# A change to a kernel

A Trainium2 kernel in raw Bass. Each change is traced through the code before it is run; then its result is given, and at the end why.

## The inputs

From the reference program:

~~~python
D_MODEL = 1024
BATCH = 1
SEQ = 1024
DEPTH = 1
DEC_BATCH = 8
DEC_SEQ = 1
PAST_LEN = 2048
PAGE_SIZE = 128
H_A = 4
HD_A = 64
G_B = 4
CHUNK_B = 128
W_B = 256
H_C = 4
HD_C = 64
DILATED_PAIRS = ((128, 1), (512, 4), (2048, 16))
WINDOW_C = 2048
N_BUCKETS = 32
MAX_DIST = 2048
POOL_WINDOWS = (2, 4, 8, 16)
G_D = 4
C_D = 64
POOL_BUF = 15
N_BRANCH = 4
MIX_W = 256
Q_BLOCK = 128
D_IN = 3 * H_A * HD_A + H_A + 2 * W_B + 3 * H_C * HD_C + G_D * C_D
N_EXPERTS = 16
N_GROUPS = 4
TOP_K = 2
D_EXPERT = 256
ALPHA = (2 * DEPTH) ** 0.25
BETA = (8 * DEPTH) ** -0.25
LN_EPS = 1e-5
NEG_INF = -1e30
kernel_name = 'hybrid_fox_gmlp_dilated_pool_moe_step'
~~~

The reference program's inputs, by name, type and shape:

~~~text
x_prompt: float32 [1, 1024, 1024]
x_sample: float32 [8, 1, 1024]
cache_k_a: float32 [1, 160, 128, 4, 64]
cache_v_a: float32 [1, 160, 128, 4, 64]
cache_logf_a: float32 [1, 160, 128, 4]
state_k_c: float32 [1, 8, 2048, 4, 64]
state_v_c: float32 [1, 8, 2048, 4, 64]
state_pool_d: float32 [1, 8, 15, 256]
page_table: int32 [8, 16]
w_in: float32 [1, 1024, 2308]
b_forget: float32 [1, 4]
sgu_ln_g: float32 [1, 256]
sgu_ln_b: float32 [1, 256]
w_spatial: float32 [1, 4, 128, 128]
b_spatial: float32 [1, 4, 128]
t5_table: float32 [32, 4]
w_pool: float32 [1, 4, 64, 64]
pool_scale: float32 [1, 256]
w_gate: float32 [1, 1024, 4096]
b_gate: float32 [1, 4, 1024]
w_branch: float32 [1, 4, 256, 1024]
w_out: float32 [1, 1024, 1024]
ln1_g: float32 [1, 1024]
ln1_b: float32 [1, 1024]
w_router: float32 [1024, 16]
b_router: float32 [16]
w1: float32 [1, 16, 1024, 256]
w3: float32 [1, 16, 1024, 256]
w2: float32 [1, 16, 256, 1024]
ln2_g: float32 [1, 1024]
ln2_b: float32 [1, 1024]
~~~

## The kernel

This version passes the check below. Parts that the changes do not touch are left out, as marked.

~~~python
import math
from contextlib import ExitStack
import numpy as np
import concourse.bass as bass
from concourse import mybir
F32 = mybir.dt.float32
F32R = mybir.dt.float32r
I32 = mybir.dt.int32
U32 = mybir.dt.uint32
ALU = mybir.AluOpType
ACT = mybir.ActivationFunctionType
AX = mybir.AxisListType
P = 128
D = 1024
KD = D // P
SEQ = 1024
NT = SEQ // P
NB = 8
TOK = SEQ + NB
# ... lines 20 to 22 left out
H = 4
HD = 64
W = 256
NE = 16
NG = 4
FE = 256
# ... lines 29 to 31 left out
SCALE = HD ** -0.5
# ... lines 33 to 37 left out
TBW = SEQ + P
WM = D + W
# ... lines 40 to 49 left out
def build(nc, a):
    ctx = ExitStack()
    with ctx:
        names = [0]
        BASE = 16512
        def at(off, shape, dt=F32):
            names[0] += 1
# ... lines 57 to 68 stand in the diff
            if name not in sems:
                sems[name] = ctx.enter_context(nc.semaphore(name))
            return sems[name]
        def N(name, count):
            return GOES_ON[name][1] + count
        TOKB = KD * TOK * 4
        XT, OT, MT, RING = 0, TOKB, 2 * TOKB, 3 * TOKB
        RINGB = TOKB + 8192
        QK = RING + RINGB
        VR = QK + 16384
        PD = VR + 8192
        BI = PD + 8192
        TMP = BI + 16384
        xT = at(XT, [P, KD, TOK])
# ... lines 83 to 94 stand in the diff
        tb = at(BI, [P, H, SEQ])
# ... lines 96 to 99 left out
        s_nat = at(TMP, [P, SW])
# ... lines 101 to 108 stand in the diff
        fa = at(o, [P, NT + 1, H]); o += 144
        faz = at(o, [P, NT + 1, H]); o += 144
# ... lines 111 to 113 left out
        lpre = at(o, [P, NT, H]); o += 128
        st6 = at(o, [P, 2, 6]); o += 48
        mv = at(o, [P, NT + 1, 2]); o += 80
# ... lines 117 to 125 stand in the diff
        o = MT
# ... lines 127 to 133 stand in the diff
        sC = pC[:, 0:NB * 4 * H].rearrange("p (b r h) -> p b r h", b=NB, h=H)
# ... lines 135 to 146 left out
        ltot = at(o, [P, 32]); o += 128
# ... lines 148 to 150 left out
        ones_neg = at(o, [P, P]); o += 512
# ... lines 152 to 157 stand in the diff
        t5 = at(OT + 25088, [NBUCK + 1, H])
        bands = at(PSB, [P, 4, 3, P])
# ... lines 160 to 163 left out
        ps = ctx.enter_context(nc.psum_tensor("ps", [P, 8, 512], F32))
        def pj_index(chunk, t):
# ... lines 166 to 185 stand in the diff
        SLOTS_A = {i: ["top", "spread", "total"][i:i + 1] if i < 3 else [i - 3] for i in range(18)}
# ... lines 187 to 198 stand in the diff
        WORDER = RORDER
        BATCHES = ((0, 4), (4, 7), (7, 9))
        DX = D + 4
# ... lines 202 to 213 left out
        FREE = QK + 28672
# ... lines 215 to 223 left out
        hT = at(QK + 24576, [P, 2, 2, P])
        gt = at(QK + 26624, [P, 4, 2])
        hs = at(FREE + 16384, [P, 2, FE])
# ... lines 227 to 230 left out
        zeros = at(PSB + 4 * WM + 512, [P, DX // 2])
# ... lines 232 to 235 left out
        for nm, shape, dt in (("before", [P, P], F32), ("ones2", [P, P], F32), ("valid", [P, 9], F32), ("tileno", [P, OVER], F32),
                              ("brow", [P, 16], F32), ("first", [P, 16], F32), ("base", [P, 16], F32), ("token", [P, 9], F32)):
# ... lines 238 to 253 left out
        for nm, shape, dt in (("gsc", [P, 9, 4], F32), ("gin", [P, 9, 4], F32), ("gsum", [P, 9], F32), ("grec", [P, 9], F32), ("g0", [P, 9], F32), ("top", [P, 9], F32),
                              ("pre", [P, 10, 16], F32), ("nt", [P, 16], F32), ("inc", [P, 2, 16], F32), ("so", [P, 16], F32),
                              ("slotf", [P, 2, 9], F32), ("slotS", [P, 9, 2], U32), ("slotO", [P, 9, 2], U32),
                              ("unused", [P, OVER], F32), ("to", [P, 8], U32), ("te", [P, OVER], F32), ("first_e", [P, OVER], F32), ("tei", [P, 2 * OVER], I32)):
# ... lines 258 to 289 left out
            for nm in ("before", "valid", "tileno", "first", "base", "token"):
# ... lines 291 to 393 left out
        def emit_pe2(pe, mm, tr):
            def mm3(out, hi, lo, mhi, mlo, start, stop):
                mm(out, hi, mhi, start=start, stop=False)
                mm(out, hi, mlo, start=False, stop=False)
                return mm(out, lo, mhi, start=False, stop=stop)
# ... lines 399 to 404 stand in the diff
                        hi, lo = wH[u], wL[:, u, :]
# ... lines 406 to 529 left out
        def emit_act2(act):
# ... lines 531 to 563 left out
            def scores(b):
                s0, s1 = BATCHES[b]
                act.wait_ge(S("lg"), s1)
                act.wait_ge(S("zeroed"), 2)
                for s in range(s0, s1):
                    r = rows(WORDER[s])
                    if r < P:
                        act.activation(rt["s"][0:r, s, :], ps[0:r, 6 + b % 2, s * NE:(s + 1) * NE], ACT.Sigmoid)
                        s0 = s + 1
                act.activation(rt["s"][:, s0:s1, :].rearrange("p t e -> p (t e)"), ps[:, 6 + b % 2, s0 * NE:s1 * NE], ACT.Sigmoid
                               ).then_inc(S("score"), 1)
# ... lines 575 to 637 left out
            for s in range(NT + 1):
# ... lines 639 to 644 left out
                act.activation(junk[0:r, :], z, ACT.Identity, accum_out=f[:, 0:1]).then_inc(S("sums"), 1)
                act.wait_ge(S("sums"), 3 * s + 1)
                act.activation(f[:, 1:2], f[:, 0:1], ACT.Copy, scale=-1.0 / D).then_inc(S("sums"), 1)
                act.wait_ge(S("sums"), 3 * s + 2)
# ... lines 649 to 655 stand in the diff
                dve.tensor_copy(wH[g][:], wg[:, g, 0:WM]).then_inc(S("wsplit"), 1)
# ... lines 657 to 659 left out
            def split_out_weights(k, done):
                raw, hi, lo = (w[:, bass.ds(k, 1), :].rearrange("p a n -> p (a n)") for w in (wo_raw[0], wo_hi[0], wo_lo[0]))
# ... lines 662 to 665 left out
            def merge_weight(i, n, u, last):
                ch = i * 2 + u
                for c in range(3):
# ... lines 669 to 680 left out
                    if c == 1 and not last:
# ... lines 682 to 694 stand in the diff
# ... lines 695 to 699 left out
            dve.sem_inc(S("merged"), 1)
# ... lines 701 to 715 left out
            dve.sem_inc(S("zeroed"), 1)
# ... lines 717 to 836 left out
                link(dve.tensor_tensor(R["so"][:], inc, R["nt"][:], ALU.subtract))
                link(dve.tensor_scalar(R["so"][:], R["so"][:], float(P), float(NE * P - P), ALU.mult, ALU.add))
# ... lines 839 to 868 left out
                dve.tensor_scalar(rt["to"][:, q % 8:q % 8 + 1], xg[:, u, D + 3:D + 4], 0.0 if e < NE else rt["unused"][:, e - NE:e - NE + 1],
                                  4096.0, ALU.add, ALU.add)
# ... lines 871 to 951 left out
        def _(sp):
# ... lines 953 to 1017 left out
            sp.dma_start(lgb[:], a["lf_s"].rearrange("b h -> (b h)").rearrange("(o n) -> o n", o=1)
                         .to_broadcast([P, 32])).then_inc(S("lgb"), 16)
# ... lines 1020 to 1026 stand in the diff
                lo = 64 * (g % 2)
                sp.dma_start(wpb[lo:lo + 64, g // 2, lo:lo + 64], a["w_pool"][g]).then_inc(S("bands"), 16)
            sp.wait_ge(S("sc_free"), 32)
            for h in range(H):
                src = a["tb_dram"][h, P - 1:P - 1 + P * (TBW - 1)].rearrange("(p u) -> p u", u=TBW - 1)[:, 0:SEQ]
                sp.dma_start(tb[:, h, :], src).then_inc(S("tb_in"), 16)
# ... lines 1033 to 1044 left out
        def _(pe):
            mm = nc.tensor.matmul
            def tr(out, in_, n=P):
                return nc.tensor.transpose(out, in_, ident[0:n, 0:n])
            def project(chunk, t):
                n = ORDER.index(chunk)
                cw = CHUNKS[chunk][1]
                j = pj_index(chunk, t)
                pe.wait_ge(S(f"w{n % 2}"), 32 * (n // 2 + 1))
                if n == 0:
                    pe.wait_ge(S("xs") if t == NT else S(f"xq{t // 2}"), 16)
                if j >= 2:
                    pe.wait_ge(S("evicted"), j - 1)
                r = rows(t)
                for k in range(KD):
                    if t == NT:
                        for g in range(4):
                            c = slice(g * cw // 4, (g + 1) * cw // 4)
                            m = mm(ps[32 * g:32 * g + NB, j % 2, 0:cw // 4], xT[:, k, SEQ:TOK], w_ring[:, n % 2, k, c],
                                   start=(k == 0), stop=(k == KD - 1))
                    else:
                        m = mm(ps[:, j % 2, 0:cw], xT[:, k, t * P:(t + 1) * P], w_ring[:, n % 2, k, 0:cw],
                               start=(k == 0), stop=(k == KD - 1))
                m.then_inc(S("proj"), 1)
# ... lines 1069 to 1102 left out
            def qk_transposes(chunk, t, base):
                i = TILE_ORDER.index(t)
                pe.wait_ge(S("evicted"), pj_index(chunk, t) + 1)
                if i >= 3:
                    pe.wait_ge(S(f"qkT_{chunk}"), i - 2)
# ... lines 1108 to 1115 stand in the diff
            for t in TILE_ORDER[1:]:
                project("vfa", t)
# ... lines 1118 to 1126 left out
            for h in range(H):
                for half in range(2):
# ... lines 1129 to 1132 left out
                    for q in range(4):
                        t = half * 4 + q
                        o_ = ps[:, 6 + n % 2, q * P:(q + 1) * P]
                        mm(o_, lf[:, t, h:h + 1].to_broadcast([P, P]), tri_neg[:], start=True, stop=(t == 0))
                        if t:
# ... lines 1138 to 1199 stand in the diff
# ... lines 1200 to 1206 left out
            def values_a(s):
# ... lines 1208 to 1210 left out
                if half == 0 and b >= 2:
                    pe.wait_ge(S("vo"), N("vo", b - 1))
                nr = 8 + half
                for r in range(nr):
                    a_, g = half * 8 + r, r % 4
                    w = (b * 17 + a_) * H
# ... lines 1217 to 1230 stand in the diff
                for b in range(NB):
                    for f in range(2):
                        m = mm(ps[:, bank, 384 + 2 * (NB * f + b):386 + 2 * (NB * f + b)], vo[:, b, f * P:(f + 1) * P], sel[:, 2 * f:2 * f + 2],
                               start=True, stop=True)
                m.then_inc(S("heads"), 1)
            steps = {"top": lambda: top(0), "spread": lambda: spread(0), "total": lambda: total(0),
                     "top_c": lambda: top(1), "spread_c": lambda: spread(1), "total_c": lambda: total(1)}
            def decode_slot(i):
                for step in SLOTS_A[i]:
                    if step in steps:
                        steps[step]()
# ... lines 1242 to 1253 stand in the diff
            qk_transposes("qkc", 7, 0)
            for i, t in enumerate(TILE_ORDER):
# ... lines 1256 to 1258 left out
            pe.wait_ge(S("evicted"), 45)
            for g in range(4):
                if g >= 2:
                    pe.wait_ge(S("dn"), g - 1)
                col = slice(W + 64 * g, W + 64 * g + 64)
# ... lines 1264 to 1287 left out
            def bias_c():
# ... lines 1289 to 1302 stand in the diff
            def evict(chunk, t):
                j = pj_index(chunk, t)
                act.wait_ge(S("proj"), j + 1)
                r = rows(t)
                src = ps[0:r, j % 2, :]
                if t == NT:
# ... lines 1309 to 1312 left out
                    for g in range(4):
                        src = ps[32 * g:32 * g + NB, j % 2, 0:q]
# ... lines 1315 to 1320 left out
                if chunk == "uv":
                    act.activation(uv[0:r, t, :], src, ACT.Gelu_apprx_tanh).then_inc(S("evicted"), 1)
                    return
                i = TILE_ORDER.index(t)
                if chunk in ("qka", "qkc"):
                    if i >= 3:
# ... lines 1327 to 1333 stand in the diff
                        act.wait_ge(S("obT"), NT + 1)
                        act.wait_ge(S("out_vb"), 16)
                    act.copy(va[:, t, :], src[:, 0:W])
# ... lines 1337 to 1343 stand in the diff
                evict("uv", t)
# ... lines 1345 to 1357 left out
            act.activation(fae[:], faz[:], ACT.Exp, scale=-1.0).then_inc(S("softplus"), 1)
            act.wait_ge(S("softplus"), 1)
            act.activation(fal[:], fae[:], ACT.Ln, bias=1.0).then_inc(S("softplus"), 1)
            for t in TILE_ORDER[1:]:
                evict("qka", t)
            def values_out(b):
# ... lines 1364 to 1396 stand in the diff
                        values_out(step // 2)
            attention(0)
            for i, t in enumerate(TILE_ORDER):
                if i == 2:
                    act.wait_ge(S("dsh"), 1)
                    act.activation(sA[:], sA[:], ACT.Exp).then_inc(S("dex"), 1)
# ... lines 1403 to 1416 left out
            act.sem_inc(S("oD"), 1)
# ... lines 1418 to 1420 left out
        def _(dve):
            n_chain = [0]
            def link(ins):
                n_chain[0] += 1
                ins.then_inc(S("dve_chain"), 1)
                dve.wait_ge(S("dve_chain"), n_chain[0])
# ... lines 1427 to 1460 left out
            dve.sem_inc(S("v_done"), 1)
# ... lines 1462 to 1470 left out
            def to_oT(n_branch, sem_in, sem_out):
                for t in range(NT + 1):
                    r = rows(t)
                    dve.wait_ge(S(sem_in), t + 1)
                    dst = oT[:, n_branch, :, t * P:t * P + r] if n_branch is not None else dT[:, :, t * P:t * P + r]
                    dve.tensor_copy(dst, ps[:, 4 + t % 2, 0:2 * P].rearrange("p (f r) -> p f r", f=2)[:, :, 0:r]
# ... lines 1477 to 1483 stand in the diff
                link(dve.tensor_reduce(selfs[0:NB, br, :], sd[0:NB, :].rearrange("p (h d) -> p h d", h=H), AX.X, ALU.add))
                dve.sem_inc(S("self"), 1)
            dve.wait_ge(S("evicted"), pj_index("qka", NT) + 1)
# ... lines 1487 to 1508 left out
                                  AX.X, ALU.add).then_inc(S("ks"), 1)
# ... lines 1510 to 1526 stand in the diff
            fz = fa[:].rearrange("p t h -> p t h")
            link(dve.tensor_tensor(fz, fz, bfb[:].rearrange("p (o h) -> p o h", o=1).to_broadcast([P, NT + 1, H]), ALU.add))
            link(dve.tensor_scalar(faz[:], fa[:], -1.0, None, ALU.mult))
            dve.tensor_tensor(faz[:], faz[:], fa[:], ALU.max).then_inc(S("faz"), 1)
            dve.wait_ge(S("softplus"), 2)
# ... lines 1532 to 1536 left out
            dve.sem_inc(S("lpre"), 1)
# ... lines 1538 to 1544 left out
                dve.tensor_copy(fb[:, n // 2, (n % 2) * 512:(n % 2) * 512 + 512], ps[:, 6 + n % 2, :]).then_inc(S("fb"), 1)
            def decode_out(br, bank):
                dve.wait_ge(S("heads"), N("heads", br + 1))
                for f in range(2):
                    for hh in range(2):
                        src = ps[64 * hh:64 * hh + 64, bank, 384 + 16 * f:400 + 16 * f].rearrange("p (b h) -> p b h", h=2)[:, :, hh]
                        m = dve.tensor_copy(oT[64 * hh:64 * hh + 64, 2 * br, f, SEQ:TOK], src)
# ... lines 1552 to 1605 stand in the diff
            link(dve.memset(wpb[:], 0.0))
            dve.sem_inc(S("wpb0"), 1)
# ... lines 1608 to 1658 left out
            for g in range(4):
                dve.wait_ge(S("band_mm"), 4 + g + 1)
                dve.tensor_copy(vp[:, :, W + 64 * g:W + 64 * g + 64],
                                ps[:, g % 2, :].rearrange("p (t c) -> p t c", t=NT)).then_inc(S("dn"), 1)
# ... lines 1663 to 1674 stand in the diff
                return pool.indirect_dma_start(dst, None, src, bass.IndirectOffsetOnAxis(index, 0)).then_inc(S(sem), 16)
# ... lines 1676 to 1689 left out
            def load_values_c(b):
                v = values_c(b)
                for n, (w, d) in enumerate(DILATED):
                    pool.dma_start(v[:, n, :], a["state_v"][b, PAST - w:PAST:d, :]).then_inc(S(f"vc{b % 4}"), 16)
                pool.dma_start(v[0:1, 3, :], a["s_dram"][b:b + 1, 1284:1284 + W]).then_inc(S(f"vc{b % 4}"), 16)
# ... lines 1695 to 1724 left out
            def key_step_c(b):
                if b + 1 < NB:
                    load_q(NB + b + 1, b + 1, SC["qkc"])
# ... lines 1728 to 1734 stand in the diff
            load_q(NB, 0, SC["qkc"])
            key_step_c(0)
            key_step_c(1)
            for s in range(2, 16):
                pool.wait_ge(S("dv"), s - 1)
                load_values(s)
                if s < NB:
                    pool.wait_ge(S("ks"), 16 + s - 1)
# ... lines 1743 to 1759 stand in the diff
# ... lines 1760 to 1843 left out
    for k, shape in OUTS.items():
        a[k] = nc.dram_tensor(f"out_{k}", shape, F32, kind="ExternalOutput").ap()
    for k, (shape, dt) in SCRATCH.items():
# ... lines 1847 to 1850 left out
~~~

## The check

Each version is built for the chip and then run in the instruction-level simulator with its race detector on. The run must end, and the outputs must be finite and agree with the reference within bounds. A version can fail by a data race, a semaphore race, a deadlock, NaN or inf, wrong values, a read of memory that it has not written, or a refusal by the build. The simulator fills memory that was never written with NaN and refuses most reads of bytes that still belong to an earlier tile.

## Change 1, to the kernel above

~~~diff
--- before.py
+++ after.py
@@ -57,12 +57,12 @@
             return ctx.enter_context(placed(nc, f"b{names[0]}_{off}", shape, dt, BASE + off))
         sems = {}
         GOES_ON = {
-            "hid": ("sc", 64), "h": ("sc_free", 64), "hs": ("ex", 64), "htr": ("pv", 64), "hT": ("evicted", 45),
+            "hid": ("sc", 64), "h": ("sc_free", 64), "hs": ("ex", 64), "htr": ("pv", 16), "hT": ("evicted", 45),
             "xtr": ("proj", 45), "xh": ("pt0", 64), "xl": ("ks", 24), "w13h": ("kq", 24), "w13l": ("dv", 24),
             "dna": ("tb_mm", 13), "down": ("tb_src", 13), "ya": ("obT", 9), "yb": ("dT", 9),
             "kc0": ("kdma0", 128), "kc1": ("kdma1", 128), "self": ("wsp_m", 4), "selfs": ("tbl", 48), "selfd0": ("ident", 16), "selfd1": ("cst", 352),
             "vc0": ("vdma0", 128), "vc1": ("lfg", 128), "vc2": ("vdma1", 256),
-            "vc3": ("qd0", 128), "os": ("softplus", 2), "oh": ("faz", 1), "vo": ("lpre", 1), "heads": ("ltot", 1),
+            "vc3": ("qd0", 128), "os": ("softplus", 2), "x2": ("v_done", 1), "vo": ("lpre", 1), "heads": ("ltot", 1),
         }
         def S(name):
             name = GOES_ON.get(name, (name, 0))[0]
@@ -83,12 +83,9 @@
         oT = at(OT, [P, 4, 2, TOK])
         mT = at(MT, [P, KD, TOK])
         w_ring = at(RING, [P, 2, KD, 512])
-        p_T = at(RING + TOKB, [P, 2, SEQ])
         uv = at(QK, [P, NT + 1, 512])
         qT = at(QK, [P, 2, SEQ])
         kT = at(QK + 8192, [P, 2, SEQ])
-        def q_of(br, h):
-            return qT if h % 2 == 0 else oT[:, 2 * br, :, 0:SEQ]
         va = at(VR, [P, NT, W])
         vp = at(VR, [P, NT, 512])
         fb = at(BI, [P, H, SEQ])
@@ -101,8 +98,7 @@
         o = TMP + SW * 4
         ident = at(o, [P, P]); o += 512
         nat = at(o, [P, 2, 512]); NAT = o; o += 4096
-        o_nat = nat
-        p_sb = at(o, [P, 2, SEQ]); PSB = o; o += 8192
+        PSB = o; o += 8192
         causal = at(o, [P, P]); o += 512
         bsp = at(o, [P, 4]); o += 16
         bfb = at(o, [P, H]); o += 16
@@ -117,9 +113,9 @@
         rs = at(o, [P, NT + 1]); o += 48
         rs2 = at(o, [P, NT + 1]); o += 48
         swb = at(o, [P, 2, 4]); o += 32
-        am = at(o, [P, 4]); o += 16
-        asum = at(o, [P, 4]); o += 16
-        arec = at(o, [P, 4]); o += 16
+        am = at(o, [P, 8]); o += 32
+        asum = at(o, [P, 8]); o += 32
+        arec = at(o, [P, 8]); o += 32
         lgb = at(o, [P, 32]); o += 128
         psc = at(o, [P, 2]); o += 16
         assert BASE + o <= 229368, BASE + o
@@ -127,7 +123,7 @@
         kv = at(o, [P, 2, 9, W]); o += 18432
         vo = at(o, [P, NB, W])
         lfg = at(o, [P, NB, 16, H]); o += 2048
-        lfs = at(o, [P, 2, NB, 16, H]); o += 4096
+        lfs = at(o, [P, 2, NB, 16, H]); LFS = o; o += 4096
         qb = at(o, [P, 2, W]); o += 2048
         pA, pC = at(o, [P, NB * 17 * H + 32]), at(o + 2304, [P, NB * 4 * H + 32]); o += 2304 + 640
         sA = pA[:, 0:NB * 17 * H].rearrange("p (b r h) -> p b r h", b=NB, h=H)
@@ -152,6 +148,12 @@
         selfs = at(o, [P, 2, H]); o += 32
         assert o <= RING, (o, RING)
         kq = [at(OT + (2 + u) * (TOKB // 4), [P, 8, W]) for u in range(2)]
+        halves = [at(PSB, [P, SEQ]), at(PSB + 4096, [P, SEQ])]
+        pbuf = [halves + [at(OT + 2 * (TOKB // 4) + o, [P, SEQ]) for o in (0, 4096)],
+                halves + [at(NAT, [P, SEQ]), at(LFS, [P, SEQ])]]
+        pT_even, pT_odd = at(RING + TOKB, [P, NT, 2 * P]), at(PD, [P, NT, 2 * P])
+        def pT_of(br, hh):
+            return pT_even if hh == 0 else vp[:, :, W:2 * W] if br else pT_odd
         oh_rev = at(OT, [NBUCK + 1, TBW])
         tb_src = at(OT + 4608, [P, 4, TBW])
         oh_dec = at(OT + 23040, [NBUCK + 1, 4, P])
@@ -166,20 +168,9 @@
             return PROJECTED.index((chunk, t))
         VFA_DONE = pj_index("vfa", NT - 1) + 1
         W_FREE = {2: 9, 3: VFA_DONE, 4: 27}
-        items = [(qb_, h) for qb_ in range(NT) for h in range(H)]
-        PT_USES = [[], []]
-        OUT_DONE = []
-        used = [0, 0]
-        for br in range(2):
-            for qt, _h in items:
-                PT_USES[br].append(tuple(used))
-                used[0] += 1
-                used[1] += qt >= 4
-                used[0] += _h == 1 and qt > 0
-            used[0] += 1
-            OUT_DONE.append(used[0])
-        OUT_USES = [[PT_USES[br][4 * (qt + 1) + 1][0] + 1 for qt in range(NT - 1)] + [OUT_DONE[br] - 1] for br in range(2)]
-        PTC = (OUT_DONE[0], len(items) // 2)
+        PAIRS = [(j, hp) for j in range(NT // 2) for hp in range(H // 2)]
+        UNITS = [(2 * j + a_, hp) for j, hp in PAIRS for a_ in range(2)]
+        WIDE = [sum(qt >= 4 for qt, _ in UNITS[:u]) for u in range(2 * len(PAIRS) + 1)]
         VD_A = [16 * (b + 1) * (1 + half) for b in range(NB) for half in range(2)]
         def values_c(b):
             return kv[:, b // 2 % 2, 4 * (b % 2):4 * (b % 2) + 4, :]
@@ -187,12 +178,12 @@
         for i, step in enumerate(("top_c", "spread_c", "total_c")):
             SLOTS_A[13 + i].append(step)
         SLOTS_A[17].append(15)
-        VALUES_C = {3 + 2 * b: b for b in range(NB)}
-        HEADS_C = 22
+        VALUES_C = {1: (0, 1), 2: (2, 3), 4: (4, 5), 5: (6, 7)}
+        HEADS_C = 6
         xH, xL = at(RING, [P, KD, TOK], F32R), at(XT, [P, KD, TOK], F32R)
         oH, oL = at(QK, [P, 4, 2, TOK], F32R), at(OT, [P, 4, 2, TOK], F32R)
         wg, wL = at(BI + 4608, [P, 2, WM + 1]), at(BI + 4608, [P, 2, WM + 1], F32R)
-        wH = [at(RING + TOKB, [P, WM], F32R), at(PSB, [P, WM], F32R)]
+        wH = [at(PSB, [P, WM], F32R), at(RING + TOKB, [P, WM], F32R)]
         assert BI + 4608 + 8 * (WM + 1) <= TMP and 8 * WM // 2 + 512 <= 8192
         sg = at(BI + 256, [P, 2, CH])
         prod = at(BI + 256 + 8 * CH, [P, CH])
@@ -399,6 +390,8 @@
             for n in range(4):
                 if n:
                     pe.wait_ge(S("os"), N("os", n))
+                else:
+                    pe.wait_ge(S("x2"), N("x2", 2 * KD))
                 with pe.Fori(0, KD // 2) as i:
                     for u in range(2):
                         pe.wait_ge(S("wsplit"), i * 4 + (16 * n + 2 * u + 2))
@@ -649,7 +642,7 @@
                 act.activation(junk[0:r, :], z, ACT.Square, bias=f[:, 1:2], accum_out=f[:, 2:3]).then_inc(S("sums"), 1)
                 act.wait_ge(S("sums"), 3 * s + 3)
                 act.activation(f[:, 3:4], f[:, 2:3], ACT.Sqrt, scale=1.0 / D, bias=epsb[0:r, :]).then_inc(S("sd"), 1)
-        def emit_dve2(dve, link):
+        def emit_dve2(dve, link, last_norm):
             dve.sem_inc(S("mp"), 2)
             def split_weights(g, wait, high_done):
                 dve.wait_ge(S(f"wg{g}"), wait)
@@ -682,13 +675,16 @@
                         split_weights(1 - u, i * 16 + 16 * (4 * n + u + 1), i * 4 + (16 * n + 2 * u + 3))
                 dve.sem_inc(S("merge_free"), 1)
             split_weights(0, 16, 1)
+            last_norm()
             dve.wait_ge(S("out_vc"), 16)
-            link(dve.tensor_copy(oH[:, 0], oT[:, 0]))
-            link(dve.tensor_tensor(oL[:, 0], oT[:, 0], oH[:, 0].bitcast(F32), ALU.subtract))
-            dve.sem_inc(S("so"), 1)
-            link(dve.memset(zeros[:], 0.0))
-            dve.sem_inc(S("zeroed"), 1)
+            def split_out(n):
+                link(dve.tensor_copy(oH[:, n], oT[:, n]))
+                return dve.tensor_tensor(oL[:, n], oT[:, n], oH[:, n].bitcast(F32), ALU.subtract)
+            split_out(0).then_inc(S("so"), 1)
+            dve.wait_ge(S("oD"), 1)
             for n in range(4):
+                if n < 3:
+                    split_out(n + 1).then_inc(S("os"), 1)
                 with dve.Fori(0, KD // 2 - (n == 3)) as i:
                     for u in range(2):
                         merge_weight(i, n, u, False)
@@ -1020,7 +1016,8 @@
             store_nat("qka", W, "k_a_p", None)
             load_w(4)
             sp.wait_ge(S("tb_out"), 16)
-            sp.wait_ge(S("pt_free0"), OUT_DONE[0])
+            sp.wait_ge(S("pt_free0"), 32)
+            sp.wait_ge(S("pt_free1"), 16)
             sp.dma_start(bands[:], a["bands"]).then_inc(S("bands"), 16)
             sp.wait_ge(S("wpb0"), 1)
             for g in range(4):
@@ -1108,8 +1105,8 @@
                 elif chunk == "qka":
                     pe.wait_ge(S("obT"), NT + 1)
                 else:
-                    pe.wait_ge(S("pt_free0"), PTC[0])
-                    pe.wait_ge(S("pt_free1"), PTC[1])
+                    pe.wait_ge(S("pt_free0"), 32)
+                    pe.wait_ge(S("pt_free1"), 16)
                 for f in range(4):
                     m = tr(ps[:, 4 + t % 2, f * P:(f + 1) * P], nat[:, t % 2, f * P:(f + 1) * P])
                 m.then_inc(S(f"qk_tr_{chunk}"), 1)
@@ -1138,62 +1135,75 @@
                             m = mm(o_, lpre[:, t, h:h + 1].to_broadcast([P, P]), ones_neg[:], start=False, stop=True)
                     m.then_inc(S("fb_mm"), 1)
                     n += 1
-            def attention(br, bias_ready, v_of, side):
-                def scores(n):
-                    qt, h = items[n]
+            def attention(br, bias_ready, v_of, side, tail):
+                pt_used = [32 * br, 16 * br]
+                def scores(u):
+                    qt, hp = UNITS[u]
                     L = P * (qt + 1)
-                    if n >= 2:
-                        pe.wait_ge(S("sc_free"), 32 * br + n - 1)
+                    if u:
+                        pe.wait_ge(S("sc_free"), 32 * br + (2 * u if qt >= 4 else 2 * (u - 1)))
                     for c in range(0, L, 512):
                         e = min(L, c + 512)
-                        last = e == L and br == 0
-                        m = mm(ps[:, 2 * (n % 2) + c // 512, 0:e - c], q_of(br, h)[:, h // 2, qt * P:(qt + 1) * P],
-                               kT[:, h // 2, c:e], start=True, stop=not last)
-                        if last:
-                            m = mm(ps[:, 2 * (n % 2) + c // 512, e - c - P:e - c], ident[:], causal[:],
-                                   start=False, stop=True)
-                    m.then_inc(S("sc"), 1)
-                def transposes(n):
-                    qt, h = items[n]
+                        for hh in range(2):
+                            lo = 64 * hh
+                            bank = 2 * hh + (c // 512 if qt >= 4 else u % 2)
+                            m = mm(ps[:, bank, 0:e - c], qT[lo:lo + 64, hp, qt * P:(qt + 1) * P], kT[lo:lo + 64, hp, c:e],
+                                   start=True, stop=br == 1 or e < L)
+                            if br == 1 and e == L:
+                                m.then_inc(S("sc"), 1)
+                    if br == 0:
+                        for hh in range(2):
+                            bank = 2 * hh + ((L - 1) // 512 if qt >= 4 else u % 2)
+                            w = (L - P) % 512
+                            mm(ps[:, bank, w:w + P], ident[:], causal[:], start=False, stop=True).then_inc(S("sc"), 1)
+                def transposes(u, hh):
+                    qt, hp = UNITS[u]
+                    n = 2 * u + hh
                     pe.wait_ge(S("ex"), 32 * br + n + 1)
                     for c in range(1 + (qt >= 4)):
-                        pe.wait_ge(S(f"pt_free{c}"), PT_USES[br][n][c])
+                        pe.wait_ge(S(f"pt_free{c}"), 32 * br + n if c == 0 else 16 * br + 2 * WIDE[u] + hh)
                         for k in range(4 * c, min(qt + 1, 4 * c + 4)):
-                            m = tr(ps[:, 4 + c, (k % 4) * P:(k % 4 + 1) * P], p_sb[:, n % 2, k * P:(k + 1) * P])
+                            m = tr(ps[:, 4 + c, (k % 4) * P:(k % 4 + 1) * P], pbuf[br][n % 4][:, k * P:(k + 1) * P])
                         m.then_inc(S(f"pt{c}"), 1)
-                def values(n):
-                    qt, h = items[n]
-                    if n >= 2:
-                        pe.wait_ge(S("on"), 32 * br + n - 1)
-                    side(n)
-                    for c in range(1 + (qt >= 4)):
-                        pe.wait_ge(S(f"pt_free{c}"), PT_USES[br][n][c] + 1)
-                        for k in range(4 * c, min(qt + 1, 4 * c + 4)):
-                            m = mm(ps[:, 6 + n % 2, 0:64], p_T[:, n % 2, k * P:(k + 1) * P], v_of(k, h),
-                                   start=(k == 0), stop=(k == qt))
+                def values(i):
+                    j, hp = PAIRS[i]
+                    pe.wait_ge(S("rec"), 8 * br + i + 1)
+                    pe.wait_ge(S("on"), 8 * br + i)
+                    for a_ in range(2):
+                        for hh in range(2):
+                            col = 4 * (i % 2) + 2 * a_ + hh
+                            mm(ps[64 * hh:64 * hh + 64, 7, a_ * P:(a_ + 1) * P], arec[:, col:col + 1].to_broadcast([P, 64]), ident[:],
+                               start=True, stop=True)
+                    side(i)
+                    pe.wait_ge(S("pt_free0"), 32 * br + 4 * (i + 1))
+                    if j >= 2:
+                        pe.wait_ge(S("pt_free1"), 16 * br + 2 * WIDE[2 * i + 2])
+                    for k in range(2 * j + 2):
+                        lo = 0 if k <= 2 * j else P
+                        for hh in range(2):
+                            m = mm(ps[64 * hh:64 * hh + 64, 6, lo:2 * P], v_of(k, 2 * hp + hh), pT_of(br, hh)[:, k, lo:2 * P],
+                                   start=(k == 0), stop=(k == 2 * j + 1))
                     m.then_inc(S("pv"), 1)
-                def out_transposes(qt):
-                    pe.wait_ge(S("on"), 32 * br + 4 * qt + 4)
-                    pe.wait_ge(S("pt_free0"), OUT_USES[br][qt])
-                    for f in range(2):
-                        m = tr(ps[:, 4, f * P:(f + 1) * P], o_nat[:, qt % 2, f * P:(f + 1) * P])
-                    m.then_inc(S("ot"), 1)
                 bias_ready()
                 scores(0)
-                scores(1)
-                for n in range(32):
-                    transposes(n)
-                    if n + 2 < 32:
-                        scores(n + 2)
-                    values(n)
-                    if items[n][1] == 1 and items[n][0] > 0:
-                        out_transposes(items[n][0] - 1)
-                out_transposes(NT - 1)
+                for u in range(16):
+                    if u < 15:
+                        scores(u + 1)
+                    if u % 2 == 0 and u:
+                        values(u // 2 - 1)
+                    transposes(u, 0)
+                    transposes(u, 1)
+                tail()
+                values(7)
             def bias_a():
                 pe.wait_ge(S("fb"), 8)
                 pe.wait_ge(S("evicted"), 27)
                 pe.wait_ge(S("qkT_qka"), 8)
-            attention(0, bias_a, lambda k, h: va[:, k, h * 64:h * 64 + 64], lambda n: None)
+            def tail_a():
+                pe.wait_ge(S("sc_free"), 32)
+                project("qkc", NT)
+                project("qkc", 0)
+            attention(0, bias_a, lambda k, h: va[:, k, h * 64:h * 64 + 64], lambda i: None, tail_a)
             def top(br):
                 pe.wait_ge(S("dmx"), br + 1)
                 tr(ps[:, 6, 0:P], mx[:]).then_inc(S("dmx_tr"), 1)
@@ -1217,14 +1227,14 @@
                     m = mm(ps[32 * g:32 * g + 32, 2 + b % 2, 0:W], pA[:, w:w + 32], kv[:, half, r, :],
                            start=(a_ < 4), stop=(a_ >= 13))
                 m.then_inc(S("dv"), 1)
-            def values_of_c(b, n):
+            def values_of_c(b, bank):
                 pe.wait_ge(S("dp"), 2)
                 pe.wait_ge(S(f"vc{b % 4}"), N(f"vc{b % 4}", 64 * (b // 4 + 1)))
                 if b >= 2:
                     pe.wait_ge(S("vo"), N("vo", NB + b - 1))
                 for r in range(4):
                     w = (b * 4 + r) * H
-                    m = mm(ps[32 * r:32 * r + 32, 6 + n % 2, P:P + W], pC[:, w:w + 32], values_c(b)[:, r, :], start=True, stop=True)
+                    m = mm(ps[32 * r:32 * r + 32, bank, W:2 * W], pC[:, w:w + 32], values_c(b)[:, r, :], start=True, stop=True)
                 m.then_inc(S("dv"), 1)
             def heads_out(br, bank):
                 pe.wait_ge(S("vo"), N("vo", NB * (br + 1)))
@@ -1242,12 +1252,11 @@
                     else:
                         values_a(step)
             pe.wait_ge(S("ltot"), 1)
-            pe.wait_ge(S("on"), 32)
+            pe.wait_ge(S("on"), 8)
             mm(ps[:, 6, 0:32], trisA[:], ltot[:], start=True, stop=True).then_inc(S("lsuf"), 1)
-            pe.wait_ge(S("pt_free0"), OUT_DONE[0])
-            pe.wait_ge(S("sc_free"), 32)
             for i, t in enumerate(TILE_ORDER):
-                project("qkc", t)
+                if i >= 2:
+                    project("qkc", t)
                 if i >= 2:
                     qk_transposes("qkc", TILE_ORDER[i - 1], 0)
                 decode_slot(i)
@@ -1289,14 +1298,12 @@
                 pe.wait_ge(S("tb_in"), 64)
                 pe.wait_ge(S("oDn"), 6)
                 pe.wait_ge(S("so"), 1)
-            def side_c(n):
-                if n in VALUES_C:
-                    values_of_c(VALUES_C[n], n)
-                if n == HEADS_C:
-                    heads_out(1, 6 + n % 2)
-            attention(1, bias_c, lambda k, h: vp[:, k, h * 64:h * 64 + 64], side_c)
-            pe.wait_ge(S("on"), 64)
-            pe.wait_ge(S("pt_free0"), OUT_DONE[1])
+            def side_c(i):
+                for n, b in enumerate(VALUES_C.get(i, ())):
+                    values_of_c(b, 7 - n)
+                if i == HEADS_C:
+                    heads_out(1, 7)
+            attention(1, bias_c, lambda k, h: vp[:, k, h * 64:h * 64 + 64], side_c, lambda: None)
             emit_pe2(pe, mm, tr)
         @block.scalar
         def _(act):
@@ -1327,7 +1334,7 @@
                         act.wait_ge(S(f"qk_tr_{chunk}"), i - 2)
                         act.wait_ge(S(f"st{t % 2}"), 16 * (t // 2 + 4 * (chunk == "qkc")))
                     elif chunk == "qkc":
-                        act.wait_ge(S("ot"), NT)
+                        act.wait_ge(S(f"st{t % 2}"), 16 * 4)
                     act.copy(nat[:, t % 2, :], src).then_inc(S("evicted"), 1)
                 elif chunk == "vfa":
                     if i == 1:
@@ -1337,7 +1344,7 @@
                     act.copy(fa[:, t, :], src[:, W:W + H]).then_inc(S("evicted"), 1)
                 else:
                     if i == 1:
-                        act.wait_ge(S("pv"), 32)
+                        act.wait_ge(S("pv"), 8)
                         act.wait_ge(S("out_va"), 16)
                     act.copy(vp[:, t, :], src).then_inc(S("evicted"), 1)
             for t in TILE_ORDER:
@@ -1364,33 +1371,28 @@
                 act.wait_ge(S("dv"), 2 * b + 2)
                 act.copy(vo[:, b, :], ps[:, 2 + b % 2, 0:W]).then_inc(S("vo"), 1)
             def attention(br):
-                def weights(n):
-                    qt, h = items[n]
-                    L = P * (qt + 1)
+                def weights(u, hh):
+                    qt, hp = UNITS[u]
+                    n = 2 * u + hh
+                    p_ = pbuf[br][n % 4][:, 0:P * (qt + 1)]
                     act.wait_ge(S("sc_free"), 32 * br + n + 1)
-                    act.activation(p_sb[:, n % 2, 0:L], p_sb[:, n % 2, 0:L], ACT.Exp, scale=-1.0,
-                                   bias=am[:, n % 4:n % 4 + 1],
-                                   accum_out=asum[:, n % 4:n % 4 + 1]).then_inc(S("ex"), 1)
-                def blocks(n):
-                    qt, h = items[n]
-                    w = min(512, P * (qt + 1))
-                    act.wait_ge(S("pt0"), 32 * br + n + 1)
-                    if n >= 2:
-                        act.wait_ge(S("pv"), 32 * br + n - 1)
-                    act.copy(p_T[:, n % 2, 0:w], ps[:, 4, 0:w]).then_inc(S("pt_free0"), 1)
-                def out_T(qt):
-                    act.wait_ge(S("ot"), NT * br + qt + 1)
-                    act.copy(oT[:, 2 * br, :, qt * P:(qt + 1) * P],
-                             ps[:, 4, 0:2 * P].rearrange("p (f r) -> p f r", f=2)).then_inc(S("pt_free0"), 1)
-                weights(0)
-                weights(1)
-                for n in range(32):
-                    blocks(n)
-                    if n + 2 < 32:
-                        weights(n + 2)
-                    if items[n][1] == 1 and items[n][0] > 0:
-                        out_T(items[n][0] - 1)
-                out_T(NT - 1)
+                    act.activation(p_, p_, ACT.Exp, scale=-1.0, bias=am[:, n % 8:n % 8 + 1],
+                                   accum_out=asum[:, n % 8:n % 8 + 1]).then_inc(S("ex"), 1)
+                def blocks(u, hh):
+                    qt, hp = UNITS[u]
+                    nb = min(4, qt + 1)
+                    act.wait_ge(S("pt0"), 32 * br + 2 * u + hh + 1)
+                    if u >= 2 and u % 2 == 0:
+                        act.wait_ge(S("pv"), 8 * br + u // 2)
+                    act.copy(pT_of(br, hh)[:, 0:nb, u % 2 * P:u % 2 * P + P],
+                             ps[:, 4, 0:nb * P].rearrange("p (k r) -> p k r", r=P)).then_inc(S("pt_free0"), 1)
+                weights(0, 0)
+                weights(0, 1)
+                for u in range(16):
+                    for hh in range(2):
+                        blocks(u, hh)
+                        if u < 15:
+                            weights(u + 1, hh)
             def values_ready(i):
                 for step in SLOTS_A[i]:
                     if step in range(1, 16, 2):
@@ -1477,7 +1479,6 @@
                                     ).then_inc(S(sem_out), 1)
             dve.wait_ge(S("tb_out"), 16)
             to_oT(1, "ob_tr", "obT")
-            link(dve.memset(oT[0:64, 0, :, 0:SEQ], 0.0))
             link(dve.memset(sA[:, :, 16, :], NEG))
             def self_score(br, lo):
                 link(dve.tensor_tensor(sd[0:NB, :], s_nat[0:NB, lo:lo + W], s_nat[0:NB, lo + W:lo + 2 * W], ALU.mult))
@@ -1510,17 +1511,13 @@
             for i in range(5):
                 key_sums(i)
             def qk_evict(chunk, first=1, last=8):
-                br = ("qka", "qkc").index(chunk)
                 for i in range(first, last + 1):
                     t = TILE_ORDER[i]
                     dve.wait_ge(S(f"qk_tr_{chunk}"), i)
                     if i == 1 and chunk == "qka":
                         dve.wait_ge(S("out_vb"), 16)
-                        link(dve.memset(qT[64:P], 0.0))
                     src = ps[:, 4 + t % 2, :].rearrange("p (f r) -> p f r", f=4)
-                    for h in range(2):
-                        dve.tensor_scalar(q_of(br, h)[64 * h:64 * h + 64, :, t * P:(t + 1) * P], src[64 * h:64 * h + 64, 0:2, :],
-                                          SCALE, None, ALU.mult)
+                    dve.tensor_scalar(qT[:, :, t * P:(t + 1) * P], src[:, 0:2, :], SCALE, None, ALU.mult)
                     link(dve.tensor_copy(kT[:, :, t * P:(t + 1) * P], src[:, 2:4, :]))
                     dve.sem_inc(S(f"qkT_{chunk}"), 1)
             dve.wait_ge(S("evicted"), VFA_DONE)
@@ -1552,54 +1549,67 @@
                 link(m)
                 dve.sem_inc(S("so"), 1)
             def attention(br, bias_of, side):
-                def shifted(n):
-                    qt, h = items[n]
+                def shifted(u, hh):
+                    qt, hp = UNITS[u]
                     L = P * (qt + 1)
+                    n = 2 * u + hh
                     dve.wait_ge(S("sc"), 32 * br + n + 1)
-                    src = ps[:, 2 * (n % 2):2 * (n % 2) + 2, :].rearrange("p a b -> p (a b)")[:, 0:L]
-                    dve.tensor_tensor_reduce(out=p_sb[:, n % 2, 0:L], in0=src, in1=bias_of(h, qt), scale=-1.0,
+                    if n >= 4:
+                        dve.wait_ge(S("pt0" if UNITS[u - 2][0] < 4 else "pt1"),
+                                    32 * br + n - 3 if UNITS[u - 2][0] < 4 else 16 * br + 2 * WIDE[u - 2] + hh + 1)
+                    elif br and n == 2:
+                        for x in range(2):
+                            dve.wait_ge(S(f"st{x}"), 16 * NT)
+                    bank = 2 * hh if qt >= 4 else 2 * hh + u % 2
+                    src = ps[:, bank:bank + 1 + (qt >= 4), :].rearrange("p a b -> p (a b)")[:, 0:L]
+                    dve.tensor_tensor_reduce(out=pbuf[br][n % 4][:, 0:L], in0=src, in1=bias_of(2 * hp + hh, qt), scale=-1.0,
                                              scalar=3.0e38, op0=ALU.add, op1=ALU.min,
-                                             accum_out=am[:, n % 4:n % 4 + 1]).then_inc(S("sc_free"), 1)
-                def blocks(n):
-                    qt, h = items[n]
+                                             accum_out=am[:, n % 8:n % 8 + 1]).then_inc(S("sc_free"), 1)
+                def blocks(u, hh):
+                    qt, hp = UNITS[u]
                     if qt >= 4:
-                        dve.wait_ge(S("pt1"), PT_USES[br][n][1] + 1)
-                        if n >= 2:
-                            dve.wait_ge(S("pv"), 32 * br + n - 1)
-                        w = P * (qt + 1) - 512
-                        dve.tensor_copy(p_T[:, n % 2, 512:512 + w], ps[:, 5, 0:w]).then_inc(S("pt_free1"), 1)
-                def norm(n):
-                    qt, h = items[n]
-                    dve.wait_ge(S("ex"), 32 * br + n + 1)
-                    link(dve.reciprocal(arec[:, n % 4:n % 4 + 1], asum[:, n % 4:n % 4 + 1]))
-                    dve.wait_ge(S("pv"), 32 * br + n + 1)
-                    if n == 0:
-                        for u in range(2):
-                            dve.wait_ge(S(f"st{u}"), 16 * (NT // 2) * (br + 1))
-                    if h == 0 and qt >= 2:
-                        dve.wait_ge(S("ot"), NT * br + qt - 1)
-                    if br and n in VALUES_C:
-                        dve.tensor_copy(vo[:, VALUES_C[n], :], ps[:, 6 + n % 2, P:P + W]).then_inc(S("vo"), 1)
-                    if br and n == HEADS_C:
-                        decode_out(1, 6 + n % 2)
-                    dve.tensor_scalar(o_nat[:, qt % 2, h * 64:h * 64 + 64], ps[:, 6 + n % 2, 0:64],
-                                      arec[:, n % 4:n % 4 + 1], None, ALU.mult).then_inc(S("on"), 1)
-                shifted(0)
-                shifted(1)
-                for n in range(32):
-                    blocks(n)
-                    if n + 2 < 32:
-                        shifted(n + 2)
-                        if br and n + 2 == 31:
-                            dve.wait_ge(S("sc_free"), 64)
-                            dve.sem_inc(S("merge_free"), 2)
-                    norm(n)
-                    side(n)
+                        dve.wait_ge(S("pt1"), 16 * br + 2 * WIDE[u] + hh + 1)
+                        if u % 2 == 0:
+                            dve.wait_ge(S("pv"), 8 * br + u // 2)
+                        dve.tensor_copy(pT_of(br, hh)[:, 4:qt + 1, u % 2 * P:u % 2 * P + P],
+                                        ps[:, 5, 0:(qt - 3) * P].rearrange("p (k r) -> p k r", r=P)).then_inc(S("pt_free1"), 1)
+                def inverse_sums(i):
+                    dve.wait_ge(S("ex"), 32 * br + 4 * (i + 1))
+                    col = 4 * (i % 2)
+                    dve.reciprocal(arec[:, col:col + 4], asum[:, col:col + 4]).then_inc(S("rec"), 1)
+                def norm(i):
+                    j, hp = PAIRS[i]
+                    dve.wait_ge(S("pv"), 8 * br + i + 1)
+                    if br:
+                        for n, b in enumerate(VALUES_C.get(i, ())):
+                            dve.tensor_copy(vo[:, b, :], ps[:, 7 - n, W:2 * W]).then_inc(S("vo"), 1)
+                        if i == HEADS_C:
+                            decode_out(1, 7)
+                    to = oT[:, 2 * br, hp, j * 2 * P:(j + 1) * 2 * P]
+                    link(dve.tensor_copy(to, ps[:, 7, 0:2 * P]))
+                    dve.tensor_tensor(to, ps[:, 6, 0:2 * P], to, ALU.mult).then_inc(S("on"), 1)
+                shifted(0, 0)
+                shifted(0, 1)
+                for u in range(16):
+                    if u and u % 2 == 0:
+                        inverse_sums(u // 2 - 1)
+                    if u < 15:
+                        shifted(u + 1, 0)
+                        shifted(u + 1, 1)
+                    if br and u == 14:
+                        dve.wait_ge(S("sc_free"), 64)
+                        dve.sem_inc(S("merge_free"), 2)
+                    if u and u % 2 == 0:
+                        norm(u // 2 - 1)
+                    blocks(u, 0)
+                    blocks(u, 1)
+                    side(u)
+                inverse_sums(7)
+                return lambda: norm(7)
             def side_a(n):
                 if n == 1:
                     key_sums(15)
-            attention(0, lambda h, qt: fb[:, h, 0:P * (qt + 1)], side_a)
-            link(dve.memset(oT[0:64, 2, :, 0:SEQ], 0.0))
+            attention(0, lambda h, qt: fb[:, h, 0:P * (qt + 1)], side_a)()
             link(dve.memset(sC[:, :, 3, :], 0.0))
             dve.wait_ge(S("evicted"), pj_index("qkc", NT) + 1)
             self_score(1, SC["qkc"])
@@ -1663,12 +1673,8 @@
             dve.sem_inc(S("dn"), 1)
             to_oT(None, "d_tr", "dT")
             decode_out(0, 6)
-            def split_x(k):
-                link(dve.tensor_copy(xH[:, k, :], xT[:, k, :]))
-                dve.tensor_tensor(xL[:, k, :], xT[:, k, :], xH[:, k, :].bitcast(F32), ALU.subtract)
-            attention(1, lambda h, qt: tb[:, h, SEQ - P - P * qt:SEQ],
-                      lambda n: split_x(n // 3) if n < 24 and n % 3 == 1 else None)
-            emit_dve2(dve, link)
+            last_norm = attention(1, lambda h, qt: tb[:, h, SEQ - P - P * qt:SEQ], lambda u: None)
+            emit_dve2(dve, link, last_norm)
         @block.gpsimd
         def _(pool):
             def gather(dst, src, index, sem):
@@ -1728,7 +1734,7 @@
                 pool.wait_ge(S(f"qd{b % 2}"), 64 + 16 * (b // 2 + 1))
                 pool.wait_ge(S(f"kc{b % 2}"), N(f"kc{b % 2}", 48 * (b // 2 + 1)))
                 times_q(kc[:, b % 2], kc[:, b % 2], 3, NB + b)
-            pool.wait_ge(S("pv"), 32)
+            pool.wait_ge(S("pv"), 8)
             keys_c(0)
             keys_c(1)
             pool.wait_ge(S("sd_qkc"), 16)
@@ -1743,17 +1749,27 @@
                     keys_c(s)
                     key_step_c(s)
             pool.wait_ge(S("sd_vpd"), 16)
-            for b in range(NB):
-                pool.wait_ge(S("dv"), 15 + b // 2 if b < 4 else 16 + b - 3)
+            def split_x(k, n):
+                pool.tensor_copy(xH[:, k, :], xT[:, k, :]).then_inc(S("x2"), 1)
+                pool.wait_ge(S("x2"), N("x2", 2 * n + 1))
+                pool.tensor_tensor(xL[:, k, :], xT[:, k, :], xH[:, k, :].bitcast(F32), ALU.subtract).then_inc(S("x2"), 1)
+            for b in range(4):
+                pool.wait_ge(S("dv"), 15 + b // 2)
                 load_values_c(b)
-            pool.wait_ge(S("so"), 2)
-            pool.wait_ge(S("pv"), 64)
-            pool.wait_ge(S("pt_free0"), OUT_DONE[1])
-            pool.wait_ge(S("out_vc"), 16)
-            for n in range(1, 4):
-                pool.tensor_copy(oH[:, n], oT[:, n]).then_inc(S("oh"), 1)
-                pool.wait_ge(S("oh"), N("oh", n))
-                pool.tensor_tensor(oL[:, n], oT[:, n], oH[:, n].bitcast(F32), ALU.subtract).then_inc(S("os"), 1)
+            pool.wait_ge(S("proj"), 45)
+            split_x(2, 0)
+            pool.wait_ge(S("dn"), 1)
+            for k in range(3, KD):
+                split_x(k, k - 2)
+            for b in range(4, NB):
+                if b == 6:
+                    pool.wait_ge(S("oD"), 1)
+                    split_x(0, KD - 2)
+                    split_x(1, KD - 1)
+                pool.wait_ge(S("dv"), 16 + b - 3)
+                load_values_c(b)
+            pool.wait_ge(S("pv"), 16)
+            pool.memset(zeros[:], 0.0).then_inc(S("zeroed"), 1)
             emit_pool2(pool)
 def placed(nc, name, shape, dt, offset):
     class _C:
~~~

### Trace

1. Hunks in order.
 - Semaphore aliases: `htr` on `pv` from 16; `oh` gone; `x2` on `v_done` from 1.
 - `p_T`, `q_of`, `o_nat`, `p_sb` go; `PSB` stays as an offset.
 - `am`, `asum`, `arec` widen to 8 columns. `LFS` names the offset of `lfs`.
 - `halves`, `pbuf`, `pT_even`, `pT_odd` placed over PSB, OT, NAT, LFS, RING+TOKB, PD.
 - `PAIRS`, `UNITS`, `WIDE` replace the use tables. `VALUES_C`, `HEADS_C` now go by pair.
 - `wH` order swapped. PE phase 2 waits on `x2`. DVE phase 2 takes `last_norm`, splits all of oT.
 - SP and PE waits on `pt_free0/1` become 32/16.
 - PE, ACT and DVE attention rewritten: scores in banks 0-3, transposes 4-5, values 6, inverse sums 7. `tail_a` projects two qkc tiles.
 - Memsets of half queries removed; qT written whole.
 - Pool: `pv` wait 8, `split_x` moved here, `zeros` memset moved here.

2. Scores. For u=0, hh=0 writes bank 0 and hh=1 bank 2; u=1 writes banks 1 and 3; from u=8 (qt=4) both banks of each half are used. Could two row tiles meet in one bank? `bank = 2 * hh + ...` keeps rows 0-63 in banks 0/1 and rows 64-127 in 2/3. The causal matmul takes all rows and follows them. Both query and key halves start at `lo`, so zero padding is no longer needed, and the removed memsets leave no reader. Reuse: u=1 waits 0, u=2 waits 2, u=8 waits 16, u=15 waits 30; each covers the earlier reader of its banks.

3. Counts per branch: `sc` 32, `sc_free` 32, `ex` 32, `pt0` 32, `pt1` 16 (eight wide units), `pv` 8, `on` 8, `rec` 8. Totals 64/64/64/64/32/16 match the bases `("sc_free", 64)`, `("pt0", 64)`, `("pv", 16)`.

4. Is there a cycle? At u=2i PE issues scores(2i+1), then values(i-1), then transposes(2i). values(i-1) needs `rec` i, which DVE gives first at u=2i, out of `ex` 4i from ACT's iteration 2i-2; it needs `pt_free0` 4i from ACT blocks(2i-1), and `on` i-1 from norm(i-2). ACT blocks(2i,0) wait for `pv` i, which is issued ahead of transposes(2i). First trip i=1, middle i=4 and the last values(7) (`on` 7 from u=14, `rec` 8 from `inverse_sums(7)`) all resolve.

5. Inverse sums. `asum` column n%8 with n=2u+hh equals 4*(i%2)+2a+hh, the column PE reads. A broadcast `arec` as stationary with `ident` moving gives arec[r] on 64 rows. `norm` copies bank 7 to SBUF under `link`, then multiplies bank 6 by SBUF: one PSUM input, legal under the Trainium skill's PSUM page. Bank 6's k=2j+1 matmul touches only columns P:2P, where pT has data.

6. `pbuf` reuse inside a branch: shifted(n) waits for the transpose of n-4: narrow `n - 3`, wide 2*WIDE[u-2]+hh+1. Both are exact. Branch 0 slots 2 and 3 lie at OT+16512..24704, which is `kq[0]`. `key_sums(15)` runs after shifted(1); which kq buffer it takes is in lines left out, though two buffers suggest `kq[1]`.

7. Branch 1 slots. NAT: n=2 waits `st0`, `st1` for 128, eight stores each, so the store readers are done. Slot 3 is `at(LFS, [P, SEQ])`, 4096 bytes. What else lives there? The layout from MT is: `kv` 2*9*256*4 = 18432; then
 `vo = at(o, [P, NB, W])` with no advance of o; then `lfg` 2048 at the same offset; `lfs` at MT+20480, 4096 bytes; `qb` at MT+24576. So vo covers MT+18432..26624, 1024 bytes per b, and LFS (MT+20480..24576) is exactly vo[:, 2:6]. In branch A this overlay served vo after the lfs data was consumed. In branch 1 both vo and the new slot are live.

8. Follow that. `VALUES_C` = {1:(0,1), 2:(2,3), 4:(4,5), 5:(6,7)}. DVE norm(2), at u=6, executes `dve.tensor_copy(vo[:, b, :], ps[:, 7 - n, W:2 * W])` for b=2,3, bytes MT+20480..22528. Just before, in the same u=6 trip, shifted(7, 1) has n=15, 15%4=3, L=4*128=512: it writes LFS bytes 0..2048, the same bytes. ACT weights(7,1) exponentiates them in place after `sc_free` 32+16; PE transposes(7,1) read them after `ex`.

9. Does anything order DVE's vo copy with these? norm(2) waits `pv` 8+3 only. `pv` 11 comes from values(2), which PE issues in iteration 6 before transposes(6). ACT weights(7,1) follow its blocks(6,1), which waits for transposes(6,1), later still than values(2). So after `pv` 11 the vo copies and ACT's exp on the same bytes run with no wait between them. PE's transposes(7,1) likewise wait on `ex`, not on DVE's copy. `sc_free` from shifted(7,1) precedes norm(2) and so orders nothing after it. The Trainium skill's overview says that engines are parallel and unsynchronised access to one memory is a hazard. This is a race on every schedule.

10. Values would suffer as well: shifted at n=19, 23, 27 rewrites LFS after vo[:,2:4] is stored, while `heads_out(1, 7)` reads all of vo only at i=6 (PE iteration 14). The branch C decode heads for b=2..5 would be probabilities, finite but wrong.

11. Remaining places. Phase 2: wH[0] at PSB is written after DVE's last `pt1` wait, which follows all transposes of `halves`; wH[1] over pT_even is written after `last_norm` waited for `pv` 16. oH[:,0..3] over qT, kT and vp comes after `pv` 16 too; oT[:,3] waits `oD`. `zeros` waits `pv` 16. `x2`: split_x(2,0) waits 1 above base, split_x(3,1) waits 3, the last waits 15, and PE waits 16. Who reads RING+12384 until `dn` 1 is in lines left out. Pool loads: b=4 waits `dv` 17, after values_of_c(0), and `proj`, `dn` and `oD` should all precede attention(1), so no cycle shows. `tail_a` writes banks 0 and 1 after `sc_free` 32; the first nat eviction waits `st` 64.

12. Weighing. The build has nothing printed to refuse and no cycle appears, so the run should reach branch 1. There the `pbuf[1][3]` and vo overlay gives unordered DVE writes against ACT's in-place exp and PE's reads at u=6..7. The detector should report that before outputs are compared; wrong values stand behind it. The forecast is a data race.

Verdict before the run: it fails with a data race (chance of passing: 4 in 100).

### Result

The version failed with a data race.

~~~text
RaceCondition: Single-core race (core 0)
WRITE(b39_84480_87) without proper synchronization with prior op WRITE(b70_86528_118) which is DVE instruction #365, but this WRITE is only synchronized with DVE instructions through #362.
Prior Instruction I-9191 : DVE TENSOR_TENSOR_REDUCE_ADD_MIN wait:S[pt0]>=44 out=[dt.float32@b70_86528_118_set:[[1024, 128], [1, 512]], dt.float32@b33_211072_81_set+7:[[8, 128], [1, 1]]] in=[dt.float32@ps_set+1536:[[4096, 128], [1, 512]], dt.float32@b11_173056_59_set+3584:[[4096, 128], [1, 512]], 300000000000000000000000000000000000000, -1] isa_opcode=174 verify=True op_name=TENSOR_TENSOR_REDUCE_ADD_MIN rd1_en=True subdim=0 shape=CustomDveShape.TTSS imm2=0.0 row=1 perf_max=0 stateful=False 
Current Instruction I-9193 : DVE TensorCopy wait:S[pv]>=11 out=[dt.float32@b39_84480_87_set+512:[[2048, 128], [1, 256]]] in=[dt.float32@ps_set+3840:[[4096, 128], [1, 256]]]  update:S[lpre]++1
~~~

## Trying a fix

Steps 7 to 9 found this overlay: `b39_84480_87` is `vo`, `b70_86528_118` is `pbuf[1][3]`. The message names the copy of b=2 after `shifted(7, 1)`, both on DVE. Branch 1 must stop using `LFS`; rotating three buffers there needs no other memory.

~~~diff
--- before.py
+++ after.py
@@ -124,5 +124,5 @@
         vo = at(o, [P, NB, W])
         lfg = at(o, [P, NB, 16, H]); o += 2048
-        lfs = at(o, [P, 2, NB, 16, H]); LFS = o; o += 4096
+        lfs = at(o, [P, 2, NB, 16, H]); o += 4096
         qb = at(o, [P, 2, W]); o += 2048
         pA, pC = at(o, [P, NB * 17 * H + 32]), at(o + 2304, [P, NB * 4 * H + 32]); o += 2304 + 640
@@ -151,5 +151,5 @@
         halves = [at(PSB, [P, SEQ]), at(PSB + 4096, [P, SEQ])]
         pbuf = [halves + [at(OT + 2 * (TOKB // 4) + o, [P, SEQ]) for o in (0, 4096)],
-                halves + [at(NAT, [P, SEQ]), at(LFS, [P, SEQ])]]
+                halves + [at(NAT, [P, SEQ])]]
         pT_even, pT_odd = at(RING + TOKB, [P, NT, 2 * P]), at(PD, [P, NT, 2 * P])
         def pT_of(br, hh):
@@ -1164,5 +1164,5 @@
                         pe.wait_ge(S(f"pt_free{c}"), 32 * br + n if c == 0 else 16 * br + 2 * WIDE[u] + hh)
                         for k in range(4 * c, min(qt + 1, 4 * c + 4)):
-                            m = tr(ps[:, 4 + c, (k % 4) * P:(k % 4 + 1) * P], pbuf[br][n % 4][:, k * P:(k + 1) * P])
+                            m = tr(ps[:, 4 + c, (k % 4) * P:(k % 4 + 1) * P], pbuf[br][n % len(pbuf[br])][:, k * P:(k + 1) * P])
                         m.then_inc(S(f"pt{c}"), 1)
                 def values(i):
@@ -1375,5 +1375,5 @@
                     qt, hp = UNITS[u]
                     n = 2 * u + hh
-                    p_ = pbuf[br][n % 4][:, 0:P * (qt + 1)]
+                    p_ = pbuf[br][n % len(pbuf[br])][:, 0:P * (qt + 1)]
                     act.wait_ge(S("sc_free"), 32 * br + n + 1)
                     act.activation(p_, p_, ACT.Exp, scale=-1.0, bias=am[:, n % 8:n % 8 + 1],
@@ -1555,7 +1555,10 @@
                     n = 2 * u + hh
                     dve.wait_ge(S("sc"), 32 * br + n + 1)
-                    if n >= 4:
-                        dve.wait_ge(S("pt0" if UNITS[u - 2][0] < 4 else "pt1"),
-                                    32 * br + n - 3 if UNITS[u - 2][0] < 4 else 16 * br + 2 * WIDE[u - 2] + hh + 1)
+                    prev = n - len(pbuf[br])
+                    if prev >= 0:
+                        if UNITS[prev // 2][0] < 4:
+                            dve.wait_ge(S("pt0"), 32 * br + prev + 1)
+                        else:
+                            dve.wait_ge(S("pt1"), 16 * br + 2 * WIDE[prev // 2] + prev % 2 + 1)
                     elif br and n == 2:
                         for x in range(2):
@@ -1563,5 +1566,5 @@
                     bank = 2 * hh if qt >= 4 else 2 * hh + u % 2
                     src = ps[:, bank:bank + 1 + (qt >= 4), :].rearrange("p a b -> p (a b)")[:, 0:L]
-                    dve.tensor_tensor_reduce(out=pbuf[br][n % 4][:, 0:L], in0=src, in1=bias_of(2 * hp + hh, qt), scale=-1.0,
+                    dve.tensor_tensor_reduce(out=pbuf[br][n % len(pbuf[br])][:, 0:L], in0=src, in1=bias_of(2 * hp + hh, qt), scale=-1.0,
                                              scalar=3.0e38, op0=ALU.add, op1=ALU.min,
                                              accum_out=am[:, n % 8:n % 8 + 1]).then_inc(S("sc_free"), 1)
~~~

Branch 1 no longer touches `vo`. `shifted(u + 1, 1)` now waits for `transposes(u, 0)`, which needs only scores, exponentials and evictions from earlier DVE trips, so no cycle forms; branch 0 keeps its exact counts. `NAT` still first serves n=2. The last two items now use `halves`, and `blocks(15, 1)` waits for their final transpose before `wH[0]` is written. A fault hidden later, in phase 2 or left-out lines, is the main risk. Chance of passing: 77 in 100.

The patched version passed the check.

The run confirms that taking the fourth slot off `vo` cures the fault; the patched version was not run on a chip. Branch 1 gives up one buffer, and its new waits are exact for three. The forecast's "Branch 1 no longer touches `vo`" holds only for the slots of `pbuf[1]`: `norm` still copies into `vo` in branch 1. The forecast's "needs only scores, exponentials and evictions from earlier DVE trips" is false: at even u from 2 on, PE first issues `values(u // 2 - 1)`, which needs `rec` from the same trip. DVE issues that `rec` before `shifted`, so there is still no cycle.

## Why change 1 failed

The detector's rule decides it: issue order on DVE alone does not order two writes to the same bytes. Before the change the probabilities lay in `p_sb` at PSB, off the bytes of `vo`.

The code settles harm on a chip. Even in strict DVE order the copy can land on probabilities that ACT has yet to exponentiate or PE to transpose, since no wait orders it after them.

The trace in hindsight. Step 7 decided it by adding the layout in bytes; steps 8 and 9 found the buffer, the trip and the wait.

Step 12 is false in one forecast: "The detector should report that" pointed to DVE writes against ACT's in-place exp and PE's reads. The reported pair is two DVE writes. Step 8 had put both on the same bytes in one trip, but step 9 weighed only ACT and PE against the copy. Those accesses are unordered too, though no run shows them.

Step 10's overwritten heads follow from the code (not run), and the patched version lacks that fault, since it has no slot on `vo`. Steps 6, 7 (the use of `lfs` in branch A) and 11 leaned partly on left-out lines. The later pass closes their doubts in the simulator only.

To carry over. When a change puts a new buffer over an old name's bytes, find every tensor that covers any of those bytes, including those placed without advancing `o`, and compare lifetimes. Count two DVE writes to the same bytes as a pair that needs a completion wait, direct or through another engine, or an explicit drain between them.
